# A change to a kernel

A Trainium2 kernel in raw Bass. Each change is traced through the code before it is run; then its result is given, and at the end why.

## The inputs

From the reference program:

~~~python
D_MODEL = 1024
BATCH = 1
SEQ = 256
DEPTH = 1
D_FF = 2816
F_GROUPS = 4
F_GROUP_CH = 128
F_WIDTH = F_GROUPS * F_GROUP_CH
DA_HEADS = 4
DA_HEAD_DIM = 64
DA_V_DIM = 2 * DA_HEAD_DIM
QK_WIDTH = DA_HEADS * 2 * DA_HEAD_DIM
V_WIDTH = DA_HEADS * DA_V_DIM
GATE_WIDTH = 2 * D_MODEL
IN_WIDTH = F_WIDTH + 2 * QK_WIDTH + V_WIDTH + GATE_WIDTH
REL_BUCKETS = 32
REL_MAX_DIST = 128
Q_BLOCK = 128
NORM_EPS = 1e-6
SUBLN_EPS = 1e-5
DEPTH_2 = 2
CHUNK = 64
N_A_LAYERS = DEPTH_2 // 2
N_B_LAYERS = DEPTH_2 - N_A_LAYERS
A_WIDTH = 2 * D_MODEL
A_GROUP_LEN = 128
A_HEAD_CH = 128
A_HEADS = A_WIDTH // A_HEAD_CH
B_HEAD_DIM = 64
B_HEADS = D_MODEL // B_HEAD_DIM
B_WIDTH = B_HEADS * B_HEAD_DIM
B_PREV_CHUNKS = 8
B_BAND = (B_PREV_CHUNKS + 1) * CHUNK
B_LEFT_PAD = B_PREV_CHUNKS * CHUNK
REL_CLIP = 256
N_REL = 2 * REL_CLIP + 1
EPS = 1e-6
NEG_INF = -1e30
_drawn_inputs = setup_inputs
def setup_inputs(seed=0):
    out = dict(first_inputs(seed))
    for name, value in second_inputs(seed + 1).items():
        if name != "x":
            out[name + "_2"] = value
    return out
def setup_inputs(seed=0):
    import zlib
    import numpy as np
    out = dict(_drawn_inputs(seed))
    spreads = {}
    factors = {'ffn1_norm': 4.879,
     'mix_norm': 2.947,
     'lambda_k1': 8.0,
     'lambda_q2': 8.0,
     'subln_g': 7.006,
     'ffn2_norm': 6.946,
     'a_norm_g_2': 3.753,
     'a_ln_g_2': 8.0,
     'a_ln_b_2': 8.0,
     'kv_norm_g_2': 8.0,
     'b_norm_g_2': 8.0,
     'final_norm_g_2': 2.843}
    for name, (base, spread) in spreads.items():
        noise = np.random.default_rng([zlib.crc32(name.encode()), seed]).standard_normal(out[name].shape)
        drawn = base * np.exp(spread * noise) if base else spread * noise
        out[name] = __import__('jax').numpy.asarray(drawn.astype(out[name].dtype))
    for name, factor in factors.items():
        out[name] = (out[name] * factor).astype(out[name].dtype)
    return out
~~~

## The kernel

This version passes the check below. Parts that the changes do not touch are left out, as marked.

~~~python
from contextlib import ExitStack
import numpy as np
import concourse.bass as bass
from concourse import mybir
from concourse.alu_op_type import AluOpType as ALU
P = 128
TOK = 256
NT = TOK // P
D = 1024
KD = D // P
BC = 256
FF = 2816
NF = FF // BC
HEADS1, VDIM1, DH = 4, 128, 64
HEADS2 = 16
AW = 2048
CHUNK = 64
# ... lines 18 to 21 left out
BUCKETS = list(range(15, -1, -1)) + list(range(17, 32))
STEPS = [1 - n for n in N_FROM[::-1]] + N_FROM
NSTEP = len(STEPS)
# ... lines 25 to 43 left out
NTH = {b: n for n, b in enumerate(BLOCKS)}
NB = len(BLOCKS)
NRAW, NHL = 4, 4
LEAD = 3
LANDED, _of_slot = [], [0] * NRAW
for _n, _b in enumerate(BLOCKS):
    _of_slot[_n % NRAW] += 32 if _b[1] == "yab" else 16
# ... lines 51 to 61 stand in the diff
GAINS = ["ffn1_norm", "mix_norm", "ffn2_norm", "final_norm", "a_norm_g_2", "kv_norm_g_2", "b_norm_g_2",
         "final_norm_g_2"]
def rows_done(g, t, half=1):
    return 2 * UNITS.index((g, t)) + half + 1
def squares_done(g, t):
    return 2 * [u for u in UNITS if u[0] != 6].index((g, t)) + 2
SEMS = {
# ... lines 69 to 72 left out
    "ident": "identity (2 steps)", "half": "the exponent -1/2",
    "acc_end": "banks of ACC that TensorE has ended (3 a phase; the last one counts in used)",
    "res": "half rows of X that took ACC", "ssq": "half rows squared", "var": "variances for GpSimd",
    "rsqrt": "powers by GpSimd", "xn": "half rows normalised", "xt_ps": "banks of transposed rows",
    "xt_hi": "their hi parts", "xt_lo": "their lo parts", "out_done": "output stored",
    "silu": "first gate (bank G) -> SA", "act_b": "second gate (bank U) -> SB", "h": "h in SBUF",
    "hh": "hi part of h", "hl": "lo part of h", "hT": "h of token-major blocks transposed",
    "yab_f": "Fourier half of a yab block multiplied", "gated_f": "Fourier branch gated", "gated_o": "attention branch gated",
    "bias_pos": "positions, bucket table and steps loaded", "bias_rel": "steps of bias_prepare",
    "bias_sign": "ScalarE's signs of key - query - step", "bias_prod": "its products of them with head 3's rises",
    "bias_dve": "VectorE's sums (3 heads a step)", "bias_acc": "GpSimd's additions for head 3",
    "bias_out": "heads 0 and 1 -> SBUF",
    "lam": "VectorE's steps of lambda", "lam_act": "exponentials of lambda",
    "m_q": "Q -> SBUF", "m_k": "K -> SBUF", "m_v": "V -> SBUF", "m_uf": "Fourier input -> SBUF",
    "m_s": "score banks", "m_add": "bias added", "m_max": "row maxima", "m_neg": "negated maxima",
    "m_exp": "exponentials", "m_rcp": "1 / row sums", "m_c2": "lambda / row sum", "m_t2": "second softmax scaled",
    "m_attn": "attention rows", "m_pT_ps": "attention transposed", "m_pT": "and in SBUF", "m_pv": "attention * V",
    "m_on": "o -> SBUF", "m_sq": "o squared", "m_ssq": "sums of o squared", "m_onn": "o normalised (4 a step)",
# ... lines 91 to 100 stand in the diff
    "b_pT_ps": "probabilities transposed (3)", "b_pTa": "banks G, U of them in SBUF (2)", "b_pTb": "bank R",
    "b_pv": "probabilities * V", "b_oz": "o / row sum (2)", "b_sz": "silu(z)", "b_ozz": "o * silu(z)",
    "b_ozT": "and transposed",
}
def build(nc, T, out):
    f32, f32r, i32 = mybir.dt.float32, mybir.dt.float32r, mybir.dt.int32
    ACT, AX = mybir.ActivationFunctionType, mybir.AxisListType
    ctx = ExitStack()
    with ctx:
        KB = 1024
        cursor = [-(-nc.sbuf_base // 64) * 64]
        def at(name, cols, dt, offset):
            return nc.alloc_sbuf_tensor_at(name, [P, cols], dt, offset=offset)
# ... lines 114 to 122 left out
        X = sb("residual", NT * D)
        XN = sb("xn", NT * D)
        xn1 = cursor[0] - 4 * D
        HH_LAST, HL_LAST = at("h_hi_last", 512, f32r, xn1), at("h_lo_last", 512, f32r, xn1 + 2 * KB)
        XT = [sb("xT_hi", KD * TOK, f32r), sb("xT_lo", KD * TOK, f32r)]
        GAIN = [sb("gain0", D), sb("gain1", D)]
        SA, SB, H = sb("stage_a", 512), sb("stage_b", 512), sb("h", 512)
        HH, HL = sb("h_hi", 512, f32r), sb("h_lo", 512, f32r)
        OSQ = at("o_squared", 512, f32, cursor[0] - 2 * KB)
        IDENT = sb("ident", P)
        ST = sb("stats", 112)
        HALF = sb("minus_half", 4)
        r0 = region(16 * KB)
        XK = [at("xTk_hi", KD * TOK, f32r, r0), at("xTk_lo", KD * TOK, f32r, r0 + 8 * KB)]
        FT = [at("fourierT_hi", 4 * TOK, f32r, r0), at("fourierT_lo", 4 * TOK, f32r, r0 + 4 * KB)]
        OT = [at("attnT_hi", 4 * TOK, f32r, r0 + 8 * KB), at("attnT_lo", 4 * TOK, f32r, r0 + 12 * KB)]
        VG = at("v_gelu", NT * AW, f32, r0)
        a0 = region(44 * KB)
# ... lines 141 to 152 left out
        SGN = [at(f"bias_sign{b}", 512, f32, r0 + b * 2 * KB) for b in range(4)]
        BASE = at("bias_base", HEADS1, f32, a0 + 43 * KB + 512)
# ... lines 155 to 172 stand in the diff
            return ap.rearrange("p (a c) -> p a c", a=a)
        def fbc(ap, n):
# ... lines 175 to 204 left out
        def hi(act, n):
            if n < NB:
                act.wait_ge(full[n % NRAW], LANDED[n])
                if n >= NHL:
                    act.wait_ge(S["used"], n - NHL + 1)
                act.activation(HI[n % NHL][:, :], RAW[n % NRAW][:, :], ACT.Copy).then_inc(S["hi"], 1)
        def lo(dve, n):
            if n < NB:
                dve.wait_ge(S["hi"], n + 1)
                dve.tensor_tensor(LO[n % NHL][:, :], RAW[n % NRAW][:, :], HI[n % NHL][:, :].bitcast(f32),
                                  ALU.subtract).then_inc(S["lo"], 1)
        def lo_half(dve, n, half):
            if half == 0:
                dve.wait_ge(S["hi"], n + 1)
            c = slice(half * KD * BC // 2, (half + 1) * KD * BC // 2)
            op = dve.tensor_tensor(LO[n % NHL][:, c], RAW[n % NRAW][:, c], HI[n % NHL][:, c].bitcast(f32), ALU.subtract)
            if half:
                op.then_inc(S["lo"], 1)
# ... lines 223 to 228 left out
        def to_features(pe, n, bank, x, k0=0, nk=KD, half_way=0):
# ... lines 230 to 241 left out
        def to_tokens(pe, n, bank, x, tiles=range(NT), half_way=0, ks=range(KD)):
# ... lines 243 to 257 left out
        def contract_part(pe, ph, i, t, halves=(0, 1)):
# ... lines 259 to 275 left out
        def contract_last(pe, ph, q=None):
# ... lines 277 to 289 left out
        def transposes(pe, q, t):
            g = q if q < 3 else q + 1
            for half in range(2):
                b = 2 * t + half
                pe.wait_ge(S["xn"], rows_done(g, t, half))
                for k in range(4):
                    c = t * D + (4 * half + k) * P
                    end = pe.transpose(xt_bank(q, b)[:, k * P:(k + 1) * P], XN[:, c:c + P], IDENT[:, :])
                end.then_inc(S["xt_ps"], 1)
        def pe_ffn(pe, ph, q, after=None):
# ... lines 300 to 433 left out
        def pe_gates(pe):
# ... lines 435 to 469 left out
            for i in range(2, 4):
# ... lines 471 to 473 left out
                if i == 2:
# ... lines 475 to 524 stand in the diff
            for bank, heads in ((G, (0, 2)), (U, (1, 3))):
# ... lines 526 to 530 left out
                end.then_inc(S["b_s"], 1)
# ... lines 532 to 562 left out
        def b_ozT(pe, i):
            pe.wait_ge(S["b_ozz"], i + 1)
            for r in range(2):
                for qt in range(NT):
                    end = pe.transpose(R[:, r * TOK + qt * P:r * TOK + (qt + 1) * P],
# ... lines 568 to 574 stand in the diff
                if i == 0:
                    pe.wait_ge(S["xt_lo"], 16 + 1)
                    to_tokens(pe, n, M, XK, (0,), half_way=16 + 2)
                    transposes(pe, 4, 1)
                    pe.wait_ge(S["xt_lo"], 16 + 3)
                    to_tokens(pe, n, M, XK, (1,), half_way=16 + 4).then_inc(S["used"], 1)
# ... lines 581 to 622 left out
        def half_row(t, c):
            return slice(t * D + c * 512, t * D + (c + 1) * 512)
        def square(act, g, t, c):
            act.activation(SA[:, :] if (t, c) == (1, 0) else XN[:, half_row(t, c)], X[:, half_row(t, c)], ACT.Square,
                           scale=D ** -0.5,
                           accum_out=ST[:, 4 * g + 2 * t + c:4 * g + 2 * t + c + 1]).then_inc(S["ssq"], 1)
        def variance(dve, g, t):
            dve.wait_ge(S["ssq"], squares_done(g, t))
            c = RS_COL["norm", g, t][0]
            k = 4 * g + 2 * t
            dve.tensor_scalar(ST[:, c:c + 1], ST[:, k:k + 1], ST[:, k + 1:k + 2], 1e-6, ALU.add,
                              ALU.add).then_inc(S["var"], 1)
# ... lines 635 to 637 left out
            pool.tensor_tensor(ST[:, c:c + w], ST[:, c:c + w], HALF[:, 0:w], ALU.pow).then_inc(S["rsqrt"], 1)
        def rows(dve, g, t, dst, rstd_of=None):
            what = ("norm", g if rstd_of is None else rstd_of, t)
            c = RS_COL[what][0]
            dve.wait_ge(S["rsqrt"], RS_ORDER.index(what) + 1)
            dve.wait_ge(S[f"gain{g % 2}"], 16 * (g // 2 + 1))
            for n in range(2):
                dve.scalar_tensor_tensor(out=dst[:, half_row(t, n)], in0=X[:, half_row(t, n)], scalar=ST[:, c:c + 1],
                                         in1=GAIN[g % 2][:, n * 512:(n + 1) * 512], op0=ALU.mult,
                                         op1=ALU.mult).then_inc(S["xn"], 1)
        def add_acc(dve, t, c, scale):
            dve.scalar_tensor_tensor(out=X[:, half_row(t, c)], in0=ACC[2 * t + c][:, :], scalar=scale,
                                     in1=X[:, half_row(t, c)], op0=ALU.mult, op1=ALU.add).then_inc(S["res"], 1)
# ... lines 651 to 653 left out
        def xt_hi(act, q, x, b):
            act.wait_ge(S["xt_ps"], 4 * q + b + 1)
            act.activation(xt_dst(x[0], b), v3(xt_bank(q, b)[:, :], 4), ACT.Copy).then_inc(S["xt_hi"], 1)
# ... lines 657 to 660 left out
        def h_hi(act, ph, i):
            if 0 < i < COUNT[ph] - 1:
                act.wait_ge(S["used"], NTH[ph, CONTRACT[ph], i - 1] + 1)
            if (ph, i) == ("ffn2", 0):
                act.wait_ge(S["hT"], 1)
                act.activation(HH[:, :], M[:, :], ACT.Copy).then_inc(S["hh"], 1)
                return
            act.wait_ge(S["h"], H0[ph] + i + 1)
            act.activation(h_parts(ph, i)[0][:, :], H[:, :], ACT.Copy).then_inc(S["hh"], 1)
        def act_norm(act, r, g, q=None, x=None):
            for t, c in ((0, 0), (0, 1), (1, 0), (1, 1)):
                if q is not None and (t, c) == (1, 0):
                    xt_hi(act, q, x, 0)
                act.wait_ge(S["res"], 4 * r + 2 * t + c + 1)
                square(act, g, t, c)
            if q is not None:
                for b in range(1, 4):
                    xt_hi(act, q, x, b)
        def act_turn(act, r, g, q, x, n):
            hi(act, n + 1)
            for t in range(NT):
                for c in range(2):
                    act.wait_ge(S["res"], 4 * r + 2 * t + c + 1)
                    square(act, g, t, c)
                hi(act, n + 2 + t)
                xt_hi(act, q, x, 2 * t)
                xt_hi(act, q, x, 2 * t + 1)
        def act_ffn(act, ph):
            for i in range(NF):
                n = NTH[ph, "gate", i]
                bias = ph == "ffn1"
# ... lines 692 to 708 left out
                if 0 < i < NF - 1:
                    h_hi(act, ph, i)
                    hi(act, n + 2 + LEAD)
# ... lines 712 to 719 stand in the diff
                act.wait_ge(S["m_neg"], 2 * j + b // 2 + 1)
                for s in range(2):
                    o = XN[:, b * 512 + s * TOK:b * 512 + (s + 1) * TOK]
                    act.activation(o, o, ACT.Exp, bias=ST[:, 80 + 2 * b + s:81 + 2 * b + s],
                                   accum_out=ST[:, 88 + 2 * b + s:89 + 2 * b + s]).then_inc(S["m_exp"], 1)
# ... lines 725 to 757 left out
        def act_mixin(act):
# ... lines 759 to 776 left out
            m_pT_act(act, 0)
# ... lines 778 to 783 stand in the diff
            n = NTH["gates", "ga", 0]
            def gate_a(i):
                act.wait_ge(S["used"], NTH["gates", "ga", i] + 1)
                act.wait_ge(S["h"], H0["gates"] + i)
                act.activation(SA[:, :], G[:, :], ACT.Sigmoid).then_inc(S["silu"], 1)
# ... lines 789 to 818 left out
            hi(act, n + 15)
# ... lines 820 to 869 stand in the diff
            act.wait_ge(S["b_pT_ps"], 3 * i + 2)
            act.activation(PTB[:, 512:1024], U[:, :], ACT.Copy).then_inc(S["b_pTa"], 1)
        def h_hi_chunk(act, i):
            act.wait_ge(S["b_ozT"], i + 1)
            if 0 < i < 3:
                act.wait_ge(S["used"], NTH["chunk", "bout", i - 1] + 1)
            act.activation(h_parts("chunk", i)[0][:, :], R[:, :], ACT.Copy).then_inc(S["hh"], 1)
        def act_chunk(act):
            for i in range(4):
                n = NTH["chunk", "v", i]
                act.wait_ge(S["used"], n + 1)
# ... lines 881 to 887 stand in the diff
                else:
                    act.wait_ge(S["h"], H0["chunk"])
                act.activation(SB[:, :], G[:, :], ACT.Copy).then_inc(S["b_k"], 1)
                hi(act, n + 1 + LEAD)
                act.wait_ge(S["used"], n + 3)
                act.activation(GAIN[0][:, 0:512], U[:, :], ACT.Copy, scale=DH ** -0.5).then_inc(S["b_q"], 1)
                if i:
                    h_hi_chunk(act, i - 1)
                for c in range(8):
# ... lines 897 to 900 left out
                    act.activation(o, o, ACT.Exp, bias=ST[:, 80 + c:81 + c],
                                   accum_out=ST[:, 88 + c:89 + c]).then_inc(S["b_exp"], 1)
# ... lines 903 to 915 left out
        def h_lo(dve, ph, i):
            dve.wait_ge(S["hh"], H0[ph] + i + 1)
            a, b = h_parts(ph, i)
            src = M if (ph, i) == ("ffn2", 0) else H
            dve.tensor_tensor(b[:, :], src[:, :], a[:, :].bitcast(f32), ALU.subtract).then_inc(S["hl"], 1)
        def dve_turn(dve, r, g, q, ph, scale, x, n):
# ... lines 922 to 953 left out
        def dve_norm1(dve, q, g, x):
            xt_lo(dve, q, x, 0)
            variance(dve, g, 1)
            xt_lo(dve, q, x, 1)
            rows(dve, g, 1, XN)
            xt_lo(dve, q, x, 2)
            xt_lo(dve, q, x, 3)
# ... lines 961 to 1023 left out
        def bias_out(act):
            act.wait_ge(S["bias_dve"], 3 * NSTEP)
            for h, bank in enumerate((M, R)):
                act.activation(B1_OF[:, :, h, :], v3(bank[:, :], NT), ACT.Copy).then_inc(S["bias_out"], 1)
# ... lines 1028 to 1139 left out
            dve.tensor_scalar(r, r, 1.0 / VDIM1, 1e-5, ALU.mult, ALU.add).then_inc(S["var"], 1)
# ... lines 1141 to 1166 left out
        def dve_gates(dve):
            n = NTH["gates", "ga", 0]
            def gated(i):
                dve.wait_ge(S["yab_f"], i + 1)
                dve.wait_ge(S["silu"], H0["gates"] + i + 1)
                dve.tensor_tensor(SA[:, :], M[:, :], SA[:, :], ALU.mult).then_inc(S["gated_f"], 1)
                dve.wait_ge(S["used"], NTH["gates", "yab", i] + 1)
                dve.wait_ge(S["act_b"], i + 1)
                dve.tensor_tensor(SB[:, :], R[:, :], SB[:, :], ALU.mult).then_inc(S["gated_o"], 1)
                dve.wait_ge(S["gated_f"], i + 1)
                dve.wait_ge(S["gated_o"], i + 1)
                dve.wait_ge(S["hl"], H0["gates"] + i)
                dve.tensor_tensor(H[:, :], SA[:, :], SB[:, :], ALU.add).then_inc(S["h"], 1)
# ... lines 1180 to 1199 left out
            for c in range(14, 17):
                lo(dve, n + c)
# ... lines 1202 to 1268 stand in the diff
            hb = HB[:, i * 4 * TOK:(i + 1) * 4 * TOK].rearrange("p (h k) -> p h k", h=4)
            for n, bank in enumerate((G, U)):
                dve.wait_ge(S["b_s"], 4 * i + n + 1)
                dve.tensor_tensor(v3(XN[:, 0:D], 4)[:, n::2, ::-1], v3(bank[:, :], 2)[:, :, ::-1], hb[:, n::2, :],
                                  ALU.add).then_inc(S["b_add"], 1)
            dve.wait_ge(S["b_add"], 3 * i + 2)
            dve.tensor_reduce(ST[:, 80:84], v3(XN[:, 0:D], 4), AX.X, ALU.max).then_inc(S["b_max"], 1)
# ... lines 1276 to 1284 left out
        def b_oz_dve(dve, i):
# ... lines 1286 to 1292 left out
            dve.tensor_tensor(H[:, :], H[:, :], SA[:, :], ALU.mult).then_inc(S["b_ozz"], 1)
        def b_hl_dve(dve, i):
            dve.wait_ge(S["hh"], H0["chunk"] + i + 1)
            a, b = h_parts("chunk", i)
            dve.tensor_tensor(b[:, :], R[:, :], a[:, :].bitcast(f32), ALU.subtract).then_inc(S["hl"], 1)
        def b_pT_dve(dve, i):
            dve.wait_ge(S["b_pT_ps"], 3 * i + 3)
# ... lines 1300 to 1319 stand in the diff
                else:
                    dve.wait_ge(S["b_hb"], 16)
                    dve.memset(v3(HB[:, :], HEADS2)[0:CHUNK, :, 0:CHUNK], NEG).then_inc(S["b_mask"], 1)
# ... lines 1323 to 1325 left out
                dve.reciprocal(ST[:, 88:96], ST[:, 88:96]).then_inc(S["b_rcp"], 1)
# ... lines 1327 to 1336 left out
        def pool_bias(pool):
            for s in range(1, NSTEP):
                pool.wait_ge(S["bias_prod"], s + 1)
                pool.wait_ge(S["lo"], AFTER_LO[s])
                if s > 1:
# ... lines 1342 to 1348 stand in the diff
        block = ctx.enter_context(nc.Block())
        @block.sync
        def _(sp):
            for t in range(NT):
                sp.dma_start(X[:, t * D:(t + 1) * D], T["x"][0, t * P:(t + 1) * P, :]).then_inc(S[f"x_in{t}"], 16)
# ... lines 1354 to 1357 left out
            for m, name in enumerate(("lambda_q1", "lambda_k1", "lambda_q2", "lambda_k2")):
                sp.dma_start(LQ[:, m * DH:(m + 1) * DH], T[name][0].partition_broadcast(P)).then_inc(S["const_in"], 16)
            sp.dma_start(SUBG[:, :], T["subln_g"][0].partition_broadcast(P)).then_inc(S["const_in"], 16)
            sp.dma_start(CC[:, :], T["dft_ch"]).then_inc(S["const_in"], 16)
            sp.dma_start(CS[:, :].rearrange("p (t c k) -> p t c k", t=NT, c=2), T["dft_tok"]).then_inc(S["const_in"], 16)
            for n in range(LEAD, NB):
                b = BLOCKS[n - LEAD]
                if b == ("gates", "ga", 0):
# ... lines 1366 to 1372 stand in the diff
                    load_gain(sp, 6)
# ... lines 1374 to 1382 left out
        def _(pool):
            pool.memset(IDENT[:, :], 0.0).then_inc(S["ident"], 1)
            pool.memset(HALF[:, :], -0.5).then_inc(S["half"], 1)
# ... lines 1386 to 1388 left out
            pool.wait_ge(S["half"], 1)
# ... lines 1390 to 1414 stand in the diff
            src = bass.AP(T["b_rel_bias_2"].tensor, P + 1, [[1, P], [NREL2, HEADS2], [1, TOK]])
            pool.dma_start(v3(HB[:, :], HEADS2), src).then_inc(S["b_hb"], 16)
# ... lines 1417 to 1419 left out
        def _(act):
# ... lines 1421 to 1440 left out
            act_turn(act, 0, 1, 1, XT, NTH["mixin", "v", 0])
            act_mixin(act)
# ... lines 1443 to 1452 stand in the diff
            act_norm(act, 4, 7)
        @block.vector
        def _(dve):
# ... lines 1456 to 1466 left out
            dve_ffn(dve, "ffn1")
            dve_mixin(dve)
            dve_gates(dve)
            dve_ffn(dve, "ffn2")
            dve_gmlp(dve)
            dve_chunk(dve)
            dve_residual(dve, 4, 7, "chunk", 1.0, XN)
            variance(dve, 7, 1)
            rows(dve, 7, 1, XN)
        @block.tensor
        def _(pe):
            pe.wait_ge(S["ident"], 2)
# ... lines 1479 to 1485 stand in the diff
    import concourse.bacc as bacc
# ... lines 1487 to 1495 left out
    parts = [arrays.pop(name).reshape(AW // BC, BC) for name in ("a_ln_g_2", "a_ln_b_2", "a_b_s_2")]
    arrays["a_par"] = np.concatenate(parts, axis=1)
    nc = bacc.Bacc("TRN2", target_bir_lowering=False, num_devices=1)
    T = {name: nc.dram_tensor("in_" + name, a.shape, mybir.dt.from_np(a.dtype), kind="ExternalInput").ap()
# ... lines 1500 to 1504 left out
~~~

## The check

Each version is built for the chip and then run in the instruction-level simulator with its race detector on. The run must end, and the outputs must be finite and agree with the reference within bounds. A version can fail by a data race, a semaphore race, a deadlock, NaN or inf, wrong values, a read of memory that it has not written, or a refusal by the build. The simulator fills memory that was never written with NaN and refuses most reads of bytes that still belong to an earlier tile.

## Change 1, to the kernel above

~~~diff
--- before.py
+++ after.py
@@ -51,11 +51,11 @@
     LANDED.append(_of_slot[_n % NRAW])
 H0 = {"ffn1": 0, "gates": 11, "ffn2": 15, "gmlp": 26, "chunk": 34}
 ACT_B0 = {"gates": 0, "gmlp": 4}
-UNITS = [(0, 0), (0, 1), (1, 0), (1, 1), (2, 0), (2, 1), (3, 0), (4, 0), (3, 1), (4, 1),
+UNITS = [(0, 0), (0, 1), (1, 0), (1, 1), (2, 0), (2, 1), (4, 0), (4, 1), (3, 0), (3, 1),
          (5, 0), (5, 1), (6, 0), (6, 1), (7, 0), (7, 1)]
 RS_COL = {("norm", g, t): (32 + 2 * g + t, 1) for g in (0, 1) for t in range(NT)}
 RS_COL |= {("head", 0): (74, 4), ("head", 1): (74, 4)}
-RS_COL |= {("norm", g, t): (32 + 2 * g + t, 1) for g, t in UNITS if g in (2, 3, 4)}
+RS_COL |= {("norm", 2, t): (36 + t, 1) for t in range(NT)} | {("pair", t): (38 + 2 * t, 2) for t in range(NT)}
 RS_COL |= {("ln",): (72, 2)}
 RS_COL |= {("norm", g, t): (32 + 2 * g + t, 1) for g in (5, 7) for t in range(NT)}
 RS_ORDER = list(RS_COL)
@@ -91,10 +91,12 @@
     "m_oT": "o transposed", "m_oT_hi": "its hi part", "m_oT_lo": "its lo part",
     "m_t1_ps": "channel DFT", "m_t1a": "token tile 0 of it in SBUF", "m_t1b": "token tile 1",
     "m_ft_ps": "token DFT", "m_ft_hi": "its hi part", "m_ft_lo": "its lo part",
-    "a_v": "v after gelu", "a_mu": "steps of its mean", "a_sq": "sums of (v - mean)^2", "a_zero": "W_s^T masked part",
+    "a_xg": "half rows of X times the final norm's gain", "a_pair": "steps of the two norms' variances",
+    "a_v": "v after gelu", "a_bn": "its statistics by 256", "a_mv": "its mean and variance (a token tile each)",
+    "a_mu": "its negated mean", "a_zero": "W_s^T masked part",
     "a_par": "LayerNorm parameters loaded", "a_ws": "W_s loaded", "a_wt_ps": "W_s transposed",
-    "a_wt": "and in SBUF (2 parts)", "a_vn": "v normalised (2 tiles)", "a_vg": "times gain", "a_vs": "plus bias",
-    "a_mix": "tokens mixed", "a_zu": "b_s added (2 tiles)", "a_mx": "times silu(z)",
+    "a_wt": "and in SBUF (2 parts)", "a_vg": "(v - mean) * gain (2 tiles)", "a_vs": "v after LayerNorm (2 tiles)",
+    "a_mix": "tokens mixed", "a_zu": "b_s added", "a_ss": "gelu(u) * silu(z)",
     "b_hb": "relative bias loaded", "b_mask": "chunk mask in it", "b_k": "K -> SBUF", "b_q": "Q -> SBUF",
     "b_v": "V -> SBUF", "b_s": "score banks (4 an iteration)", "b_add": "bias added (3)", "b_max": "row maxima (2)",
     "b_neg": "negated maxima (2)", "b_exp": "exponentials (8)", "b_rcp": "1 / row sums",
@@ -155,18 +157,17 @@
         STAB = at("step_table", NSTEP * 5, f32, a0 + 39 * KB)
         RBI = at("rel_bias", 32 * HEADS1, f32, a0 + 39 * KB + 704)
         POS = at("positions", 3 * TOK + 8, i32, a0 + 40 * KB + 256)
-        APAR = at("ln_slices", 3 * BC, f32, a0)
-        WS = at("ws", 2 * P, f32, a0 + 3 * KB)
-        WT = at("wsT", 2 * P, f32, a0 + 4 * KB)
-        VN = at("v_norm", 512, f32, a0 + 5 * KB)
-        VL = at("v_ln", 512, f32, a0 + 7 * KB)
-        MX = at("mixed", 512, f32, a0 + 9 * KB)
+        APAR = [at(f"ln_slices{b}", 3 * BC, f32, a0 + 3 * b * KB) for b in range(2)]
+        WS = at("ws", 2 * P, f32, a0 + 6 * KB)
+        WT = at("wsT", 2 * P, f32, a0 + 7 * KB)
+        VL = [at(f"v_ln{b}", 512, f32, a0 + 8 * KB + 2 * b * KB) for b in range(2)]
+        MX = at("mixed", 512, f32, a0 + 12 * KB)
+        BST = at("v_stats", NT * 8 * 6, f32, a0 + 14 * KB)
         HB = at("bias2", HEADS2 * TOK, f32, a0)
         PTB = at("probsT1", 4 * 2 * P, f32, a0 + 16 * KB)
         G, U, M, R = [ctx.enter_context(nc.psum_tensor(n, [P, 512], f32)) for n in ("pG", "pU", "pM", "pR")]
         ACC = [ctx.enter_context(nc.psum_tensor(f"pAcc{i}", [P, 512], f32)) for i in range(4)]
         XBANK, XBANK_M = (G, U, M, R), (G, U, R, ACC[0])
-        VSUM = ST[:, 96:112]
         S = {n: ctx.enter_context(nc.semaphore("s_" + n)) for n in SEMS}
         full = [ctx.enter_context(nc.semaphore(f"s_full{s}")) for s in range(NRAW)]
         def v3(ap, a):
@@ -475,50 +476,61 @@
                     contract(pe, "gates", 1)
             contract_last(pe, "gates", 2)
         def pe_gmlp(pe):
-            transposes(pe, 3, 0)
             n = NTH["vgate", "v", 0]
-            pe.wait_ge(S["lo"], n + 1)
-            pe.wait_ge(S["xt_lo"], 12 + 1)
-            to_tokens(pe, n, ACC[0], XT, (0,), half_way=12 + 2)
-            transposes(pe, 3, 1)
-            pe.wait_ge(S["lo"], n + 2)
-            to_tokens(pe, n + 1, ACC[1], XT, (0,))
+            for c in range(3):
+                pe.wait_ge(S["lo"], n + c + 1)
+                if c == 0:
+                    pe.wait_ge(S["xt_lo"], 12 + 1)
+                    to_tokens(pe, n, ACC[0], XT, (0,), half_way=12 + 2)
+                elif c == 1:
+                    to_tokens(pe, n + 1, ACC[1], XT, (0,))
+                else:
+                    pe.wait_ge(S["res"], 12)
+                    to_tokens(pe, n + 2, ACC[2], XT, (0,), ks=range(0, 4))
+                    transposes(pe, 3, 1)
+                    to_tokens(pe, n + 2, ACC[2], XT, (0,), ks=range(4, KD))
             pe.wait_ge(S["xt_lo"], 12 + 3)
-            to_tokens(pe, n, ACC[0], XT, (1,), half_way=12 + 4).then_inc(S["used"], 1)
-            for c in range(1, 8):
-                n = NTH["vgate", "v", c]
-                pe.wait_ge(S["lo"], n + 1)
+            for c in range(3):
+                to_tokens(pe, n + c, ACC[c], XT, (1,), half_way=0 if c else 12 + 4).then_inc(S["used"], 1)
+            for c in range(3, 8):
+                pe.wait_ge(S["lo"], n + c + 1)
                 if c >= 4:
                     pe.wait_ge(S["a_v"], 2 * (c - 4 + 1))
-                to_tokens(pe, n, ACC[c % 4], XT, (1,) if c == 1 else (0, 1)).then_inc(S["used"], 1)
-            for i in range(8):
-                n = NTH["gmlp", "z", i]
-                pe.wait_ge(S["lo"], n + 1)
-                pe.wait_ge(S["silu"], H0["gmlp"] + i)
-                to_features(pe, n, G, XT).then_inc(S["used"], 1)
+                to_tokens(pe, n + c, ACC[c % 4], XT).then_inc(S["used"], 1)
+            def w_s_transposed(i):
                 pe.wait_ge(S["a_ws"], 16 * (i + 1))
                 if i:
                     pe.wait_ge(S["a_wt"], 2 * i)
                 for h in range(2):
                     end = pe.transpose(R[:, h * P:(h + 1) * P], WS[:, h * P:(h + 1) * P], IDENT[:, :])
                 end.then_inc(S["a_wt_ps"], 1)
-                n = NTH["gmlp", "u", i]
-                pe.wait_ge(S["lo"], n + 1)
-                pe.wait_ge(S["act_b"], ACT_B0["gmlp"] + i)
-                to_features(pe, n, U, XT).then_inc(S["used"], 1)
-                pe.wait_ge(S["a_vs"], i + 1)
+            def mix(i):
+                pe.wait_ge(S["a_vs"], 2 * (i + 1))
                 pe.wait_ge(S["a_wt"], 2 * (i + 1))
                 if i:
-                    pe.wait_ge(S["a_mx"], i)
+                    pe.wait_ge(S["a_zu"], i)
                 for h in range(2):
                     for g in range(NT):
                         end = pe.matmul(M[:, h * TOK + g * P:h * TOK + (g + 1) * P],
-                                        VL[:, g * BC + h * P:g * BC + (h + 1) * P], WT[:, h * P:(h + 1) * P],
+                                        VL[i % 2][:, g * BC + h * P:g * BC + (h + 1) * P], WT[:, h * P:(h + 1) * P],
                                         start=True, stop=True)
                 end.then_inc(S["a_mix"], 1)
+            for i in range(8):
+                n = NTH["gmlp", "z", i]
+                pe.wait_ge(S["lo"], n + 1)
+                pe.wait_ge(S["silu"], H0["gmlp"] + i)
+                to_features(pe, n, G, XT).then_inc(S["used"], 1)
+                if i == 1:
+                    mix(0)
+                w_s_transposed(i)
+                pe.wait_ge(S["lo"], n + 2)
+                pe.wait_ge(S["act_b"], ACT_B0["gmlp"] + i)
+                to_features(pe, n + 1, U, XT).then_inc(S["used"], 1)
+                if i:
+                    mix(i)
                 if 0 < i < 7:
                     contract(pe, "gmlp", i - 1)
-            contract_last(pe, "gmlp")
+            contract_last(pe, "gmlp", 4)
         def b_scores(pe, i):
             pe.wait_ge(S["b_k"], i + 1)
             pe.wait_ge(S["b_q"], i + 1)
@@ -568,7 +580,6 @@
                                        H[:, qt * BC + r * P:qt * BC + (r + 1) * P], IDENT[:, :])
             end.then_inc(S["b_ozT"], 1)
         def pe_chunk(pe):
-            transposes(pe, 4, 0)
             for i in range(4):
                 n = NTH["chunk", "v", i]
                 pe.wait_ge(S["lo"], n + 1)
@@ -712,8 +723,8 @@
                     if bias:
                         bias_sign(act, step_at(i, 2))
                         bias_sign(act, step_at(i, 3))
-                if bias and i == NF - 2:
-                    bias_out(act)
+            if ph == "ffn1":
+                bias_out(act)
             h_hi(act, ph, NF - 1)
         def m_softmax_act(act, j):
             for b in range(4):
@@ -778,6 +789,7 @@
             ft_act(act, 0)
             hi(act, n + 10)
             m_softmax_act(act, 1)
+            warm(act, ACT.Sigmoid)
             m_uf_act(act, 1)
             hi(act, n + 11)
         def act_gates(act):
@@ -820,50 +832,59 @@
             gate_b(3)
             hi(act, n + 16)
             h_hi(act, "gates", 3)
-        def act_gmlp(act):
-            for t, c in ((0, 0), (0, 1), (1, 0), (1, 1)):
+        def warm(act, func):
+            act.activation(ST[:, 111:112], HALF[:, 0:1], func)
+        def act_pair(act, n):
+            hi(act, n + 1)
+            def square_x(t, c):
                 act.wait_ge(S["res"], 8 + 2 * t + c + 1)
-                square(act, 3, t, c)
-                if (t, c) == (1, 1):
-                    xt_hi(act, 3, XT, 0)
-                    xt_hi(act, 3, XT, 1)
-                if c:
-                    for half in range(2):
-                        act.wait_ge(S["xn"], rows_done(3, t, half))
-                        square(act, 4, t, half)
+                k = 12 + 2 * t + c
+                act.activation(SA[:, :], X[:, half_row(t, c)], ACT.Square, scale=D ** -0.5,
+                               accum_out=ST[:, k:k + 1]).then_inc(S["ssq"], 1)
+            def square_xg(t, c):
+                act.wait_ge(S["a_xg"], 2 * t + c + 1)
+                k = 16 + 2 * t + c
+                act.activation(SB[:, :], XN[:, half_row(t, c)], ACT.Square, scale=D ** -0.5,
+                               accum_out=ST[:, k:k + 1]).then_inc(S["ssq"], 1)
+            for c in range(2):
+                square_x(0, c)
+                square_xg(0, c)
+            hi(act, n + 2)
+            xt_hi(act, 3, XT, 0)
+            xt_hi(act, 3, XT, 1)
+            square_x(1, 0)
+            hi(act, n + 3)
+            square_x(1, 1)
+            square_xg(1, 0)
+            square_xg(1, 1)
             xt_hi(act, 3, XT, 2)
             xt_hi(act, 3, XT, 3)
+        def act_gmlp(act):
             for c in range(8):
                 n = NTH["vgate", "v", c]
                 act.wait_ge(S["used"], n + 1)
                 for t in range(NT):
                     act.activation(VG[:, t * AW + c * BC:t * AW + (c + 1) * BC], ACC[c % 4][:, t * BC:(t + 1) * BC],
-                                   ACT.Gelu_apprx_tanh,
-                                   accum_out=VSUM[:, t * 8 + c:t * 8 + c + 1]).then_inc(S["a_v"], 1)
-                if c == 7:
-                    act.wait_ge(S["a_mu"], 2)
-                    for t in range(NT):
-                        if t:
-                            act.wait_ge(S["a_sq"], t)
-                        act.activation(XN[:, :], VG[:, t * AW:(t + 1) * AW], ACT.Square, bias=ST[:, 70 + t:71 + t],
-                                       accum_out=ST[:, 72 + t:73 + t]).then_inc(S["a_sq"], 1)
-                hi(act, n + LEAD)
+                                   ACT.Gelu_apprx_tanh).then_inc(S["a_v"], 1)
+                hi(act, n + 4)
             for i in range(8):
                 n = NTH["gmlp", "z", i]
+                if i > 1:
+                    hi(act, n + 3)
                 act.wait_ge(S["used"], n + 1)
                 act.wait_ge(S["h"], H0["gmlp"] + i)
                 act.activation(SA[:, :], G[:, :], ACT.Silu).then_inc(S["silu"], 1)
-                hi(act, n + LEAD)
+                warm(act, ACT.Gelu_apprx_tanh)
+                if i != 1:
+                    hi(act, n + 4)
                 act.wait_ge(S["used"], n + 2)
                 act.activation(SB[:, :], U[:, :], ACT.Gelu_apprx_tanh).then_inc(S["act_b"], 1)
-                if i in (0, 7):
-                    h_hi(act, "gmlp", i)
-                hi(act, n + 1 + LEAD)
-                if i:
-                    if i < 7:
-                        h_hi(act, "gmlp", i)
-                    hi(act, n + 2 + LEAD)
-            hi(act, NTH["gmlp", "aout", 7] + LEAD)
+                if i < 7:
+                    warm(act, ACT.Silu)
+                    hi(act, n + 5)
+                if i == 0:
+                    hi(act, n + 6)
+                h_hi(act, "gmlp", i)
         def b_pT_act(act, i):
             act.wait_ge(S["b_pT_ps"], 3 * i + 1)
             act.activation(PTB[:, 0:512], G[:, :], ACT.Copy).then_inc(S["b_pTa"], 1)
@@ -881,7 +902,8 @@
                 if i:
                     act.wait_ge(S["b_pv"], i)
                 act.activation(XN[:, 1536:2048], M[:, :], ACT.Copy).then_inc(S["b_v"], 1)
-                hi(act, n + LEAD)
+                if i:
+                    hi(act, n + LEAD)
                 act.wait_ge(S["used"], n + 2)
                 if i:
                     act.wait_ge(S["b_s"], 4 * i)
@@ -1202,67 +1224,138 @@
             gated(3)
             h_lo(dve, "gates", 3)
             dve_turn(dve, 1, 2, 2, "gates", 1.0, XT, n + 16)
-        def dve_gmlp(dve):
-            n = NTH["vgate", "v", 0]
-            dve_residual(dve, 2, 3, "ffn2", 0.5, X)
-            variance(dve, 3, 1)
+        def dve_pair(dve, n):
+            def times_gain(t, c):
+                dve.wait_ge(S["res"], 8 + 2 * t + c + 1)
+                dve.wait_ge(S["gain1"], 16 * 2)
+                dve.tensor_tensor(XN[:, half_row(t, c)], X[:, half_row(t, c)], GAIN[1][:, c * 512:(c + 1) * 512],
+                                  ALU.mult).then_inc(S["a_xg"], 1)
+            def variances(t):
+                v1, v2 = ST[:, 38 + 2 * t:39 + 2 * t], ST[:, 39 + 2 * t:40 + 2 * t]
+                x0, x1, g0, g1 = (ST[:, k + 2 * t:k + 2 * t + 1] for k in (12, 13, 16, 17))
+                dve.wait_ge(S["ssq"], 12 + 4 * t + 3)
+                dve.tensor_scalar(v1, x0, x1, 1e-6, ALU.add, ALU.add).then_inc(S["a_pair"], 1)
+                dve.wait_ge(S["a_pair"], 2 * t + 1)
+                dve.tensor_scalar(v2, v1, 1e-6, g0, ALU.mult, ALU.add).then_inc(S["a_pair"], 1)
+                dve.wait_ge(S["a_pair"], 2 * t + 2)
+                dve.wait_ge(S["ssq"], 12 + 4 * t + 4)
+                dve.tensor_scalar(v2, v2, g1, None, ALU.add).then_inc(S["var"], 1)
+            def both_norms(t):
+                dve.wait_ge(S["rsqrt"], RS_ORDER.index(("pair", t)) + 1)
+                dve.wait_ge(S["gain0"], 16 * 3)
+                for c in range(2):
+                    o = XN[:, half_row(t, c)]
+                    dve.scalar_tensor_tensor(out=o, in0=o, scalar=ST[:, 39 + 2 * t:40 + 2 * t],
+                                             in1=GAIN[0][:, c * 512:(c + 1) * 512], op0=ALU.mult,
+                                             op1=ALU.mult).then_inc(S["xn"], 1)
+            lo_half(dve, n + 1, 0)
+            for c in range(2):
+                dve.wait_ge(S["acc_end"], 6 + c + 1)
+                add_acc(dve, 0, c, 0.5)
+                times_gain(0, c)
+            lo_half(dve, n + 1, 1)
+            variances(0)
+            both_norms(0)
+            lo_half(dve, n + 2, 0)
+            dve.wait_ge(S["acc_end"], 6 + 3)
+            add_acc(dve, 1, 0, 0.5)
             xt_lo(dve, 3, XT, 0)
             xt_lo(dve, 3, XT, 1)
-            rows(dve, 3, 1, X)
-            lo(dve, n - 2 + LEAD)
-            variance(dve, 4, 1)
-            rows(dve, 4, 1, XN)
+            dve.wait_ge(S["used"], NTH["ffn2", "down", NF - 1] + 1)
+            add_acc(dve, 1, 1, 0.5)
+            times_gain(1, 0)
+            times_gain(1, 1)
+            lo_half(dve, n + 2, 1)
+            variances(1)
+            both_norms(1)
+            lo_half(dve, n + 3, 0)
             xt_lo(dve, 3, XT, 2)
             xt_lo(dve, 3, XT, 3)
-            lo(dve, n - 1 + LEAD)
-            for c in range(7):
-                lo(dve, n + c + LEAD)
-            dve.wait_ge(S["a_v"], 16)
-            mu, var = ST[:, 70:72], ST[:, 72:74]
-            dve.tensor_reduce(mu, v3(VSUM, 2), AX.X, ALU.add).then_inc(S["a_mu"], 1)
-            dve.wait_ge(S["a_mu"], 1)
-            dve.tensor_scalar(mu, mu, -1.0 / AW, None, ALU.mult).then_inc(S["a_mu"], 1)
-            dve.wait_ge(S["a_sq"], 2)
-            dve.tensor_scalar(var, var, 1.0 / AW, 1e-6, ALU.mult, ALU.add).then_inc(S["var"], 1)
-            dve.wait_ge(S["rsqrt"], RS_ORDER.index(("ln",)) + 1)
-            dve.memset(v3(WT[:, :], 2)[CHUNK:P, :, 0:CHUNK], 0.0).then_inc(S["a_zero"], 1)
-            lo(dve, n + 7 + LEAD)
-            for i in range(8):
-                n = NTH["gmlp", "z", i]
+            lo_half(dve, n + 3, 1)
+            for t in range(NT):
+                for c in range(2):
+                    o = X[:, half_row(t, c)]
+                    dve.scalar_tensor_tensor(out=o, in0=o, scalar=ST[:, 38 + 2 * t:39 + 2 * t],
+                                             in1=GAIN[1][:, c * 512:(c + 1) * 512], op0=ALU.mult,
+                                             op1=ALU.mult).then_inc(S["xn"], 1)
+        def dve_gmlp(dve):
+            b3 = v3(BST[:, :], NT * 8)
+            def v_stats(c):
+                for t in range(NT):
+                    dve.wait_ge(S["a_v"], 2 * c + t + 1)
+                    dve.bn_stats(b3[:, t * 8 + c, :], v3(VG[:, :], NT)[:, t, c * BC:(c + 1) * BC]).then_inc(S["a_bn"], 1)
+            def v_ln(i):
+                if i > 1:
+                    dve.wait_ge(S["a_mix"], i - 1)
+                dve.wait_ge(S["a_par"], 16 * (i + 1))
+                par, x = APAR[i % 2], VL[i % 2]
+                for t in range(NT):
+                    dve.scalar_tensor_tensor(out=x[:, t * BC:(t + 1) * BC], in0=v3(VG[:, :], NT)[:, t, i * BC:(i + 1) * BC],
+                                             scalar=ST[:, 70 + t:71 + t], in1=par[:, 0:BC], op0=ALU.add,
+                                             op1=ALU.mult).then_inc(S["a_vg"], 1)
+                if i == 0:
+                    dve.wait_ge(S["rsqrt"], RS_ORDER.index(("ln",)) + 1)
+                for t in range(NT):
+                    dve.wait_ge(S["a_vg"], 2 * i + t + 1)
+                    o = x[:, t * BC:(t + 1) * BC]
+                    dve.scalar_tensor_tensor(out=o, in0=o, scalar=ST[:, 72 + t:73 + t], in1=par[:, BC:2 * BC],
+                                             op0=ALU.mult, op1=ALU.add).then_inc(S["a_vs"], 1)
+            def w_s(i):
                 if i:
                     dve.wait_ge(S["a_mix"], i)
-                    dve.wait_ge(S["a_vg"], i)
-                for t in range(NT):
-                    dve.tensor_scalar(VN[:, t * BC:(t + 1) * BC], v3(VG[:, :], NT)[:, t, i * BC:(i + 1) * BC],
-                                      ST[:, 70 + t:71 + t], ST[:, 72 + t:73 + t], ALU.add,
-                                      ALU.mult).then_inc(S["a_vn"], 1)
                 dve.wait_ge(S["a_wt_ps"], i + 1)
                 r3, w3 = v3(R[:, 0:2 * P], 2), v3(WT[:, :], 2)
                 dve.tensor_copy(w3[0:CHUNK, :, :], r3[0:CHUNK, :, :]).then_inc(S["a_wt"], 1)
                 dve.tensor_copy(w3[CHUNK:P, :, CHUNK:P], r3[CHUNK:P, :, CHUNK:P]).then_inc(S["a_wt"], 1)
-                lo(dve, n + LEAD)
+            def gated(i):
+                dve.wait_ge(S["silu"], H0["gmlp"] + i + 1)
+                dve.wait_ge(S["act_b"], ACT_B0["gmlp"] + i + 1)
+                dve.tensor_tensor(SB[:, :], SB[:, :], SA[:, :], ALU.mult).then_inc(S["a_ss"], 1)
                 dve.wait_ge(S["a_mix"], i + 1)
-                dve.wait_ge(S["a_par"], 16 * (i + 1))
                 m4, x4 = (v[:, :].rearrange("p (h g t) -> p h g t", h=2, g=NT) for v in (M, MX))
-                for g in range(NT):
-                    dve.tensor_tensor(x4[:, :, g, :], m4[:, :, g, :], v3(APAR[:, 2 * BC:3 * BC], 2),
-                                      ALU.add).then_inc(S["a_zu"], 1)
-                dve.wait_ge(S["a_zu"], 2 * i + 2)
-                dve.wait_ge(S["silu"], H0["gmlp"] + i + 1)
-                dve.tensor_tensor(MX[:, :], MX[:, :], SA[:, :], ALU.mult).then_inc(S["a_mx"], 1)
-                dve.wait_ge(S["act_b"], ACT_B0["gmlp"] + i + 1)
-                dve.wait_ge(S["a_mx"], i + 1)
+                b_s = v3(APAR[i % 2][:, 2 * BC:3 * BC], 2).unsqueeze(2).broadcast_to([P, 2, NT, P])
+                dve.tensor_tensor(x4, m4, b_s, ALU.add).then_inc(S["a_zu"], 1)
+                dve.wait_ge(S["a_ss"], i + 1)
+                dve.wait_ge(S["a_zu"], i + 1)
                 dve.wait_ge(S["hl"], H0["gmlp"] + i)
                 dve.tensor_tensor(H[:, :], MX[:, :], SB[:, :], ALU.mult).then_inc(S["h"], 1)
-                if i in (0, 7):
+            n = NTH["vgate", "v", 0]
+            for c in range(7):
+                v_stats(c)
+                lo(dve, n + 4 + c)
+            v_stats(7)
+            dve.wait_ge(S["a_bn"], 16)
+            for t in range(NT):
+                dve.bn_aggr(ST[:, 96 + 2 * t:98 + 2 * t], BST[:, t * 48:(t + 1) * 48]).then_inc(S["a_mv"], 1)
+            dve.wait_ge(S["a_mv"], 2)
+            mv = v3(ST[:, 96:100], NT)
+            dve.tensor_scalar(ST[:, 72:74], mv[:, :, 1], 1e-6, None, ALU.add).then_inc(S["var"], 1)
+            dve.tensor_scalar(ST[:, 70:72], mv[:, :, 0], -1.0, None, ALU.mult).then_inc(S["a_mu"], 1)
+            dve.memset(v3(WT[:, :], 2)[CHUNK:P, :, 0:CHUNK], 0.0).then_inc(S["a_zero"], 1)
+            dve.wait_ge(S["a_mu"], 1)
+            v_ln(0)
+            lo(dve, n + 11)
+            w_s(0)
+            n = NTH["gmlp", "z", 0]
+            lo(dve, n + 4)
+            v_ln(1)
+            lo(dve, n + 5)
+            gated(0)
+            h_lo(dve, "gmlp", 0)
+            w_s(1)
+            lo(dve, n + 6)
+            for i in range(1, 8):
+                n = NTH["gmlp", "z", i]
+                gated(i)
+                if i < 7:
+                    v_ln(i + 1)
+                    lo(dve, n + 5)
                     h_lo(dve, "gmlp", i)
-                if i < 7:
-                    lo(dve, n + 1 + LEAD)
-                if 0 < i < 7:
+                    lo(dve, n + 6)
+                    w_s(i + 1)
+                    lo(dve, n + 7)
+                else:
                     h_lo(dve, "gmlp", i)
-                    lo(dve, n + 2 + LEAD)
-                elif i == 7:
-                    lo(dve, n + 1 + LEAD)
         def b_after_v(dve, i):
             if i:
                 dve.wait_ge(S["b_pT_ps"], 3 * i)
@@ -1300,20 +1393,17 @@
             dve.tensor_copy(GAIN[0][:, 512:1024], R[:, :]).then_inc(S["b_pTb"], 1)
         def dve_chunk(dve):
             n = NTH["chunk", "v", 0]
-            dve_residual(dve, 3, 5, "gmlp", 1.0, XN)
-            dve_norm1(dve, 4, 5, XK)
-            lo(dve, n - 2 + LEAD)
+            dve_turn(dve, 3, 5, 4, "gmlp", 1.0, XK, n)
             for t in range(NT):
                 dve.wait_ge(S["xt_ps"], 16 + 2 * t + 2)
                 rows(dve, 6, t, XN, rstd_of=5)
             for b in range(4):
                 xt_lo(dve, 5, XT, b)
-            lo(dve, n - 1 + LEAD)
             for i in range(4):
                 n = NTH["chunk", "v", i]
                 if i:
                     b_oz_dve(dve, i - 1)
-                lo(dve, n + LEAD)
+                    lo(dve, n + LEAD)
                 lo(dve, n + 1 + LEAD)
                 if i:
                     b_hl_dve(dve, i - 1)
@@ -1342,7 +1432,7 @@
                     pool.wait_ge(S["bias_acc"], s - 1)
                 pool.tensor_tensor(B1_OF[:, :, 3, :], B1_OF[:, :, 3, :], v3(PROD[s % 2], NT), ALU.add).then_inc(S["bias_acc"], 1)
         def load_ln_params(pool, i):
-            pool.dma_start(APAR[:, :], T["a_par"][i, :].partition_broadcast(P)).then_inc(S["a_par"], 16)
+            pool.dma_start(APAR[i % 2][:, :], T["a_par"][i, :].partition_broadcast(P)).then_inc(S["a_par"], 16)
         def load_w_s(pool, i):
             ws = T["a_w_s_2"][0].rearrange("(n h) t s -> t n h s", h=2)
             pool.dma_start(v3(WS[:, :], 2), ws[:, i, :, :]).then_inc(S["a_ws"], 16)
@@ -1366,7 +1456,7 @@
                     load_gain(sp, 2)
                 elif b == ("ffn2", "gate", 0):
                     load_gain(sp, 3)
-                elif b == ("vgate", "v", 0):
+                elif b == ("ffn2", "gate", 1):
                     load_gain(sp, 4)
                 elif b == ("gmlp", "z", 0):
                     load_gain(sp, 5)
@@ -1390,25 +1480,19 @@
             power(pool, ("norm", 0, 0))
             power(pool, ("norm", 0, 1))
             pool_bias(pool)
-            for what in RS_ORDER[2:RS_ORDER.index(("norm", 4, 1)) + 1]:
+            for what in RS_ORDER[2:RS_ORDER.index(("pair", 1)) + 1]:
                 power(pool, what)
             pool.wait_ge(S["res"], 12)
             load_ln_params(pool, 0)
+            load_ln_params(pool, 1)
             load_w_s(pool, 0)
             power(pool, ("ln",))
-            for i in range(8):
-                pool.wait_ge(S["a_vn"], 2 * i + 2)
-                pool.wait_ge(S["a_par"], 16 * (i + 1))
-                g = APAR[:, 0:BC].unsqueeze(1).broadcast_to([P, NT, BC])
-                b = APAR[:, BC:2 * BC].unsqueeze(1).broadcast_to([P, NT, BC])
-                pool.tensor_tensor(v3(VL[:, :], NT), v3(VN[:, :], NT), g, ALU.mult).then_inc(S["a_vg"], 1)
-                pool.wait_ge(S["a_vg"], i + 1)
-                pool.tensor_tensor(v3(VL[:, :], NT), v3(VL[:, :], NT), b, ALU.add).then_inc(S["a_vs"], 1)
-                if i < 7:
-                    pool.wait_ge(S["a_wt_ps"], i + 1)
-                    load_w_s(pool, i + 1)
-                    pool.wait_ge(S["a_mx"], i + 1)
-                    load_ln_params(pool, i + 1)
+            for i in range(7):
+                pool.wait_ge(S["a_wt_ps"], i + 1)
+                load_w_s(pool, i + 1)
+                if i < 6:
+                    pool.wait_ge(S["a_zu"], i + 1)
+                    load_ln_params(pool, i + 2)
             power(pool, ("norm", 5, 0))
             power(pool, ("norm", 5, 1))
             pool.wait_ge(S["res"], 16)
@@ -1443,10 +1527,9 @@
             act_gates(act)
             act_turn(act, 1, 2, 2, XT, NTH["ffn2", "gate", 0])
             act_ffn(act, "ffn2")
-            hi(act, NTH["vgate", "v", 1])
-            hi(act, NTH["vgate", "v", 2])
+            act_pair(act, NTH["vgate", "v", 0])
             act_gmlp(act)
-            act_norm(act, 3, 5, 4, XK)
+            act_turn(act, 3, 5, 4, XK, NTH["chunk", "v", 0])
             for b in range(4):
                 xt_hi(act, 5, XT, b)
             act_chunk(act)
@@ -1479,7 +1562,7 @@
             pe_ffn(pe, "ffn1", 0, 1)
             pe_mixin(pe)
             pe_gates(pe)
-            pe_ffn(pe, "ffn2", 2)
+            pe_ffn(pe, "ffn2", 2, 3)
             pe_gmlp(pe)
             pe_chunk(pe)
 def kernel(**inputs):
~~~

### Trace

1. Hunks in order.
- UNITS puts group 4 before group 3; RS_COL gets ("pair", t) at columns 38+2t, width 2.
- SEMS gains a_xg, a_pair, a_bn, a_mv, a_ss and drops a_sq, a_vn, a_mx.
- APAR and VL become two buffers each; MX moves; BST is new; VSUM goes.
- pe_gmlp starts vgate with three blocks in ACC[0..2]; mix and w_s_transposed are split out; contract_last gets q=4.
- bias_out moves behind the ffn1 loop. New `warm` writes ST[:,111:112].
- act_pair and act_gmlp, dve_pair and dve_gmlp are rewritten; chunk turns use act_turn/dve_turn.
- sp loads gain 4 at ("ffn2","gate",1). pool loads two ln slices ahead. ffn2 passes after=3.

2. Arithmetic of the pair. v1 = mean x² + eps; v2 = eps·v1 + mean (xg)². The second norm of x·g·v1^-½ equals x·g·v2^-½ times its gain. `both_norms` uses column 39+2t and GAIN[0]; the final X uses 38+2t and GAIN[1]. The values are right.

3. ssq counts. 12 precede. act_pair order: x(0,0)=13, xg(0,0)=14, x(0,1)=15, xg(0,1)=16; then x(1,0)=17, x(1,1)=18, xg 19 and 20. `wait_ge(S["ssq"], 12 + 4 * t + 3)` gives 15 and 19, covering x0, x1, g0; the later 16 and 20 cover g1. Group 5 has index 10 and needs 22, which follows 20.

4. xn counts. (4,0) is index 6, so 13 and 14; (4,1) gives 15 and 16; X rows give 17 to 20; (5,0) starts at 21. transposes(3,·) uses g=4. `both_norms` makes 13 to 16, so these agree. gain1 at 32 is gains 1 and 3; gain0 at 48 is gains 0, 2 and 4.

5. Does XN tile 1 get overwritten while HH_LAST/HL_LAST are read? `dve.wait_ge(S["used"], NTH["ffn2", "down", NF - 1] + 1)` stands before times_gain(1,0). Closed. In-place X writes come after ssq 20, so square_x has read X.

6. Block accounting, V = vgate start, Z = V+8, C = Z+24. Act: V+1..V+3, then V+4..V+11=Z+3; i=0 adds Z+4, Z+5, Z+6; i=1 adds Z+7; i=2 adds Z+8..Z+10; i=6 adds Z+20..Z+22; i=7 adds Z+23 and C. DVE: V+1..V+3, V+4..V+10, V+11, Z+4..Z+6; i=1 adds Z+7..Z+9; i=6 adds Z+22..Z+24. act_turn then takes C+1 to C+3, and chunk i=0 skips n+LEAD. Nothing is skipped or doubled in the printed act code. The body of dve_turn is left out.

7. Deadlock in gmlp? gated(0) needs mix(0), which PE does after z1. z1 needs lo of Z+2=V+10 and silu for i=0; neither needs h. hi(Z+6) needs z1 used, so it passes before h_hi(0). w_s(1) needs a_wt_ps 2, issued before u1; u1 needs Z+3 and act_b, both present. mix(1) then gets a_wt 4. At i=2, hi(Z+8) needs aout0, contracted at i=1. No cycle.

8. Turn deadlock? hi(V+3) needs block V-1 used. PE's last contraction needs xn 14, from squares issued before that hi. It advances. The inside of contract_last is left out.

9. PSUM. ACC[2] waits res 12; ACC[3] follows on the same queue; ACC[0] for c=4 waits a_v 2. M in mix(0) follows the xt_lo 16 wait, and later mixes wait a_zu. The split ks of c=2 relies on a start at k=0 in to_tokens, which is left out.

10. VL: v_ln(i) waits a_mix i-1, so mix(i-2) has read that buffer. SA: Silu waits h at H0+i. SB: the act gelu comes after that wait. WT: w_s(i) waits a_mix i. BST at a0+14 KB ends below 16 KB and is clear of MX (12 to 14 KB).

11. SA and SB as dumps: square_x(0,0) and square_x(0,1) both write SA with no completion wait between; square_xg(1,0) and (1,1) both write SB; `warm` rewrites column 111. Is this a race? All are ACT writes, nothing reads the dumps, and the Trainium skill on TensorE calls ACT's queue strict FIFO. That speaks to queue order; whether the detector asks more of two writes is not stated. The old code did wait a_sq between its two XN writes. This remains a possible data race, not a shown one.

12. The ln slices. Old pool code issued load i+1 only after a_mx i+1, and DVE had waited a_par 16·(i+1) by then, so one DMA was in flight. New pool code:
`load_ln_params(pool, 0)` and `load_ln_params(pool, 1)`, both `.then_inc(S["a_par"], 16)`, with no wait between. DVE's v_ln(0) does `dve.wait_ge(S["a_par"], 16 * (i + 1))`, which is 16.

13. Is that 16 load 0's alone? Per the Trainium skill's DMA page, a DMA's 16 comes as single increments from engines that finish independently, and two DMAs in flight on one semaphore can fill the count early. One queue does not order completion. So some engines of load 0 may be outstanding while load 1's increments bring a_par to 16, and v_ln(0) then reads APAR[0] unfinished.

14. Does another line order load 0 before v_ln(0)? v_ln(0) also waits a_mu and, for its second half, rsqrt of ("ln",). power on pool comes after the DMA issue and does not wait for a_par. The first scalar_tensor_tensor reading par[:, 0:BC] has only a_par ≥ 16. Nothing closes it.

15. Later trips. Load i+2 is issued after a_zu i+1. gated(1) raises a_zu to 2, so load 3 goes out; v_ln(2) comes after gated(1) and waits a_par 48, while load 2 (issued after a_zu 1) may still be in flight beside load 3. The ambiguity recurs. At i=0, v_ln(1) waits 32 before gated(0), so that trip is clean.

16. Contrast: `full` is one semaphore per raw slot, gain0/gain1 are separate, and a_ws stays single: load_w_s(i+1) follows a_wt_ps i+1, which followed a_ws 16·(i+1).

17. bn operands: six columns per 256 elements, eight groups per tile, 48 columns to bn_aggr, mean at 96+2t and variance at 97+2t. Reads wait a_bn 16 and a_mv 2. `warm` reads HALF, ordered through rsqrt long before.

18. Weighing: values, counts and slots agree. The a_par wait at 16 with two DMAs outstanding holds on every schedule in which both are issued before v_ln(0), which the program allows. The repeated SA/SB dump writes come earlier but are in order on one engine. The forecast is a semaphore race on a_par, with a pass if the check treats DMAs of one queue as completing in order.

Verdict before the run: it fails with a semaphore race (chance of passing: 35 in 100).

### Result

The version deadlocked.

~~~text
DeadlockException: Deadlock detected!
simulate(): machine quiescent with 55 timeline(s) still parked — deadlock:
  core 0 I-1352: parked on SemWait { wait: SyncWait { sync_type: semaphore, id: 111, ant_name: Some("s_res"), wait_mode: sem_ge_imm, wait_value: Some(9), wait_reg: None }, receive_overhead_ns: 8 }
  core 0 I-2509: parked on SemWait { wait: SyncWait { sync_type: semaphore, id: 169, ant_name: Some("s_a_v"), wait_mode: sem_ge_imm, wait_value: Some(1), wait_reg: None }, receive_overhead_ns: 7 }
[cut]
~~~

## Trying a fix

Two waits are named; the rest of the message is cut. `s_a_v` at 1 is VectorE in `v_stats(0)`. `s_res` at 9 is the count that `square_x(0, 0)` of `act_pair` needs, 8 + 1. Only `add_acc(dve, 0, 0, 0.5)` in `dve_pair` makes the ninth `res`, but the change defines `dve_pair` and never calls it: VectorE goes from `dve_ffn(dve, "ffn2")` straight into `dve_gmlp`, which no longer holds the residual. ScalarE waits for `res`, VectorE for the gelu behind it. The repair is the missing call between these two, matching `act_pair`. Steps 12 to 15 also found two loads in flight on `a_par`, a fault that this deadlock can hide. One semaphore per `APAR` buffer keeps the double buffering and lets each wait count its own loads.

~~~diff
--- before.py
+++ after.py
@@ -95,5 +95,6 @@
     "a_v": "v after gelu", "a_bn": "its statistics by 256", "a_mv": "its mean and variance (a token tile each)",
     "a_mu": "its negated mean", "a_zero": "W_s^T masked part",
-    "a_par": "LayerNorm parameters loaded", "a_ws": "W_s loaded", "a_wt_ps": "W_s transposed",
+    "a_par0": "even LayerNorm parameters loaded", "a_par1": "odd LayerNorm parameters loaded",
+    "a_ws": "W_s loaded", "a_wt_ps": "W_s transposed",
     "a_wt": "and in SBUF (2 parts)", "a_vg": "(v - mean) * gain (2 tiles)", "a_vs": "v after LayerNorm (2 tiles)",
     "a_mix": "tokens mixed", "a_zu": "b_s added", "a_ss": "gelu(u) * silu(z)",
@@ -1288,5 +1289,5 @@
                 if i > 1:
                     dve.wait_ge(S["a_mix"], i - 1)
-                dve.wait_ge(S["a_par"], 16 * (i + 1))
+                dve.wait_ge(S[f"a_par{i % 2}"], 16 * (i // 2 + 1))
                 par, x = APAR[i % 2], VL[i % 2]
                 for t in range(NT):
@@ -1433,5 +1434,5 @@
                 pool.tensor_tensor(B1_OF[:, :, 3, :], B1_OF[:, :, 3, :], v3(PROD[s % 2], NT), ALU.add).then_inc(S["bias_acc"], 1)
         def load_ln_params(pool, i):
-            pool.dma_start(APAR[i % 2][:, :], T["a_par"][i, :].partition_broadcast(P)).then_inc(S["a_par"], 16)
+            pool.dma_start(APAR[i % 2][:, :], T["a_par"][i, :].partition_broadcast(P)).then_inc(S[f"a_par{i % 2}"], 16)
         def load_w_s(pool, i):
             ws = T["a_w_s_2"][0].rearrange("(n h) t s -> t n h s", h=2)
@@ -1552,4 +1553,5 @@
             dve_gates(dve)
             dve_ffn(dve, "ffn2")
+            dve_pair(dve, NTH["vgate", "v", 0])
             dve_gmlp(dve)
             dve_chunk(dve)
~~~

The call supplies `res` 9 to 12, `a_xg`, the two variances and `xn` 13 to 20, so ScalarE and TensorE can advance. On each `a_par` semaphore the next load follows `a_zu`, which VectorE raises after its wait for the previous load of that buffer. One more semaphore is needed. The printed counts agree, so a pass is more likely than not. Chance of passing: 70 in 100.

The patched version failed with a data race.

~~~text
RaceCondition: Single-core race (core 0)
WRITE(stage_a_69) without proper synchronization with prior op WRITE(stage_a_69) which is Activation instruction #277, but this WRITE is only synchronized with Activation instructions through #276.
Prior Instruction I-1352 : ACT Activation wait:S[s_res]>=9 out=[dt.float32@stage_a_69_set:[[512, 128], [1, 512]], dt.float32@stats_76_set+12:[[112, 128], [1, 1]]] in=[dt.float32@residual_61_set:[[2048, 128], [1, 512]], 0, 0.03125, 0] func=ActivationFunctionType.Square  update:S[s_ssq]++1
Current Instruction I-1356 : ACT Activation wait:S[s_res]>=10 out=[dt.float32@stage_a_69_set:[[512, 128], [1, 512]], dt.float32@stats_76_set+13:[[112, 128], [1, 1]]] in=[dt.float32@residual_61_set+512:[[2048, 128], [1, 512]], 0, 0.03125, 0] func=ActivationFunctionType.Square  update:S[s_ssq]++1
~~~

### A second try, on top of the first

The first cause was right and its fault is gone: I-1352, which was parked on `res` 9, has run. The race that it hid is step 11's. `square_x(0, 0)` and `square_x(0, 1)` both write `SA`, named `stage_a`; the second waits only for `res` 10, which does not show the first write complete. The same slip stands between `square_x(1, 0)` and `square_x(1, 1)`, and between the two `square_xg` writes of `SB` in each tile. `add_acc(dve, 1, 0, 0.5)` already follows `ssq` 16, so the first squares of tile 1 are ordered. `warm` rewrites column 111 without any increment; one semaphore, waited for before each later `warm`, orders those writes.

~~~diff
--- before.py
+++ after.py
@@ -96,5 +96,5 @@
     "a_mu": "its negated mean", "a_zero": "W_s^T masked part",
     "a_par0": "even LayerNorm parameters loaded", "a_par1": "odd LayerNorm parameters loaded",
-    "a_ws": "W_s loaded", "a_wt_ps": "W_s transposed",
+    "a_ws": "W_s loaded", "a_wt_ps": "W_s transposed", "warm": "one-column activations",
     "a_wt": "and in SBUF (2 parts)", "a_vg": "(v - mean) * gain (2 tiles)", "a_vs": "v after LayerNorm (2 tiles)",
     "a_mix": "tokens mixed", "a_zu": "b_s added", "a_ss": "gelu(u) * silu(z)",
@@ -791,5 +791,5 @@
             hi(act, n + 10)
             m_softmax_act(act, 1)
-            warm(act, ACT.Sigmoid)
+            warm(act, ACT.Sigmoid, 0)
             m_uf_act(act, 1)
             hi(act, n + 11)
@@ -834,10 +834,14 @@
             hi(act, n + 16)
             h_hi(act, "gates", 3)
-        def warm(act, func):
-            act.activation(ST[:, 111:112], HALF[:, 0:1], func)
+        def warm(act, func, done):
+            if done:
+                act.wait_ge(S["warm"], done)
+            act.activation(ST[:, 111:112], HALF[:, 0:1], func).then_inc(S["warm"], 1)
         def act_pair(act, n):
             hi(act, n + 1)
             def square_x(t, c):
                 act.wait_ge(S["res"], 8 + 2 * t + c + 1)
+                if c:
+                    act.wait_ge(S["ssq"], 14 + 3 * t)
                 k = 12 + 2 * t + c
                 act.activation(SA[:, :], X[:, half_row(t, c)], ACT.Square, scale=D ** -0.5,
@@ -845,4 +849,6 @@
             def square_xg(t, c):
                 act.wait_ge(S["a_xg"], 2 * t + c + 1)
+                if c:
+                    act.wait_ge(S["ssq"], 15 + 4 * t)
                 k = 16 + 2 * t + c
                 act.activation(SB[:, :], XN[:, half_row(t, c)], ACT.Square, scale=D ** -0.5,
@@ -876,5 +882,5 @@
                 act.wait_ge(S["h"], H0["gmlp"] + i)
                 act.activation(SA[:, :], G[:, :], ACT.Silu).then_inc(S["silu"], 1)
-                warm(act, ACT.Gelu_apprx_tanh)
+                warm(act, ACT.Gelu_apprx_tanh, 2 * i + 1)
                 if i != 1:
                     hi(act, n + 4)
@@ -882,5 +888,5 @@
                 act.activation(SB[:, :], U[:, :], ACT.Gelu_apprx_tanh).then_inc(S["act_b"], 1)
                 if i < 7:
-                    warm(act, ACT.Silu)
+                    warm(act, ACT.Silu, 2 * i + 2)
                     hi(act, n + 5)
                 if i == 0:
~~~

Each added wait counts only increments of instructions that ScalarE has already issued, so it cannot close a cycle. The waits for 14, 15, 17 and 19 order every repeated write of `SA` and `SB`; `warm` is counted 0, then 2i + 1 and 2i + 2. One more semaphore is used. The remaining risk is a further same-engine race in `dve_gmlp` or in the turn into the chunk phase, whose bodies are partly left out. The printed waits there cover their operands. Chance of passing: 70 in 100.

The patched version passed the check.

The runs confirm the missing call and the unordered `SA` writes. Not tested alone: the waits for `SB`, `warm` and the split `a_par`; the patched version was not run on a chip. It cures both faults and orders more than the dumps need: 14 and 15, where 13 and 14 cover the same buffer, so each also waits for the square just before it. The second try also calls the body of `dve_gmlp` partly left out, but the diff prints it whole; for the turn, the body of `dve_turn` is left out.

## Why change 1 failed

The rule of the first fault comes from the code: a `wait_ge` never passes when the increments it needs are missing or stand only behind a wait that depends on it. Before the change, `dve_residual` inside the called `dve_gmlp` supplied them. A chip would hang too, since the Trainium skill's page on hangs names unsatisfiable semaphore waits as a cause; not run.

The old `square` sent (1, 0) to `SA` and the other three dumps each to its own half row of `XN`, and the old code waited for `a_sq` between its two whole-tile squares. Nothing reads the dumped squares, only their sums, so the race message alone shows no wrong value on a chip.

The trace in hindsight. No step visited the vector block's call list. Steps 3, 4 and 6 counted `dve_pair` as if it ran: its `ssq` waits, its `xn` steps and VectorE's "V+1..V+3". Step 8 closed its deadlock question with "It advances", and step 7 found "No cycle" on the same assumption. Step 9 took the `res` 12 wait as met, and step 18's "values, counts and slots agree" is false: without the call the counts of `res`, `xn` and `lo` fall short. The printed block goes from `dve_ffn(dve, "ffn2")` to `dve_gmlp(dve)`, and no hunk adds a call beside the one for `act_pair`. Searching the text for callers of `dve_pair` would have shown it.

Step 11 raised the second fault and left it open, though it had noticed the old `a_sq` wait; step 18 then set it aside because the writes are "in order on one engine". The second run refused exactly that.

Step 18 ranked `a_par` first, but GpSimd's `pool.wait_ge(S["res"], 12)` stands before both loads, so the failing version never reaches them. The doubt is sound: load 1's increments are ordered neither after the wait for 16 nor after load 0's. No run tested that form with the pair called, since the patched version already has one semaphore per buffer.

To carry over. When a change moves a producer's waits and increments out of a called function into a new one, find the new function's call in that engine's block before counting any of its increments. Compare each engine's call list for the phase.
